# A change to a kernel

A Trainium2 kernel in Tile. Each change is traced through the code before it is run; then its result is given, and at the end why.

## The inputs

From the reference program:

~~~python
D_MODEL = 1024
BATCH = 1
SEQ = 128
DEPTH = 1
DEC_BATCH = 1
DEC_SEQ = 1024
PAST_LEN = 128
GRID_W = 64
N_DIR = 2
RWKV_HEADS = 8
RWKV_HEAD_DIM = 64
RWKV_WIDTH = RWKV_HEADS * RWKV_HEAD_DIM
DECAY_LORA = 64
ICLR_LORA = 64
GATE_LORA = 128
MLSTM_HEADS = 4
MLSTM_HEAD_DIM = 128
MLSTM_WIDTH = MLSTM_HEADS * MLSTM_HEAD_DIM
MLSTM_CHUNK = 64
D_FF = 2816
RMS_EPS = 1e-6
RWKV_GN_EPS = 64e-5
MLSTM_GN_EPS = 1e-5
DECAY_SCALE = 0.606531
RWKV_COLS = 3 * RWKV_WIDTH + N_DIR * DECAY_LORA + N_DIR * ICLR_LORA + GATE_LORA
MLSTM_COLS = 4 * MLSTM_WIDTH + 2 * N_DIR * MLSTM_HEADS
GATE_COLS = 2 * D_MODEL
IN_COLS = RWKV_COLS + MLSTM_COLS + GATE_COLS
kernel_name = 'bidir_rwkv7_mlstm_prefix_dit_step'
_first_inputs = setup_inputs
_narrow_inputs = setup_inputs
~~~

The reference program's inputs, by name, type and shape:

~~~text
x_prompt: float32 [1, 128, 1024]
x_sample: float32 [1, 1024, 1024]
c: float32 [1, 1024]
state_rwkv: float32 [1, 1, 2, 8, 64, 64]
state_mlstm_C: float32 [1, 1, 2, 4, 128, 128]
state_mlstm_n: float32 [1, 1, 2, 4, 128]
state_mlstm_m: float32 [1, 1, 2, 4]
c_ctx: float32 [1024]
ada_w: float32 [1, 1024, 6144]
ada_b: float32 [1, 6144]
norm_g: float32 [1, 4, 1024]
w_in: float32 [1, 1024, 6032]
rwkv_mu: float32 [1, 1920]
rwkv_w0: float32 [1, 2, 512]
rwkv_w_up: float32 [1, 2, 64, 512]
rwkv_a0: float32 [1, 2, 512]
rwkv_a_up: float32 [1, 2, 64, 512]
rwkv_g_up: float32 [1, 128, 512]
rwkv_kk_scale: float32 [1, 512]
rwkv_k_a: float32 [1, 512]
rwkv_r_k: float32 [1, 8, 64]
rwkv_lnx_g: float32 [1, 512]
rwkv_lnx_b: float32 [1, 512]
mlstm_conv: float32 [1, 3, 3, 1024]
mlstm_gate_b: float32 [1, 2, 2, 4]
mlstm_gn_g: float32 [1, 512]
w_branch_rwkv: float32 [1, 512, 1024]
w_branch_mlstm: float32 [1, 512, 1024]
w_out: float32 [1, 1024, 1024]
ffn_up: float32 [1, 1024, 5632]
ffn_conv: float32 [1, 3, 3, 2816]
ffn_conv_b: float32 [1, 2816]
ffn_down: float32 [1, 2816, 1024]
~~~

## The kernel

This version passes the check below. Parts that the changes do not touch are left out, as marked.

~~~python
from contextlib import ExitStack
import numpy as np
import concourse.bass as bass
import concourse.tile as tile
from concourse import mybir
F32 = mybir.dt.float32
F32R = mybir.dt.float32r
AF = mybir.ActivationFunctionType
ALU = mybir.AluOpType
PSUM = bass.MemoryType.PSUM
DRAM = bass.MemoryType.DRAM
T = 1152
NB = 9
G3 = 384
D = 1024
LC = 64
NCH = 18
DECAY = 0.606531
DFF = 2816
NFB = 22
BIG = 1.0e30
PARAM_ROWS = [
# ... lines 23 to 42 left out
def tile_kernel(tc, A, O, dbg=None, stop=None):
    with ExitStack() as ctx:
        _body(tc, ctx, A, O, dbg or {}, stop)
def _body(tc, ctx, A, O, dbg, stop):
    nc = tc.nc
    class Ordered:
        def __init__(self, eng):
            self.eng, self.on = eng, False
        def __getattr__(self, name):
            f = getattr(self.eng, name)
            return (lambda *a, **k: tc.keep_in_program_order(f(*a, **k))) if self.on else f
    v, s, gp, pe, sy = (Ordered(e) for e in (nc.vector, nc.scalar, nc.gpsimd, nc.tensor, nc.sync))
    pdma, adma, wdma = gp.dma_start, s.dma_start, s.dma_start
    def dma(*a):
        return sy.dma_start(*a)
    def pinned(it):
        for e in (v, s, gp, sy):
            e.on = True
        next(it)
        for e in (v, s, gp, sy):
            e.on = False
    dpool = ctx.enter_context(tc.tile_pool(name="dram", bufs=1, space=DRAM))
    def dram(name, shape):
        if name in dbg:
            return dbg[name]
        return dpool.tile(list(shape), F32, name=name)
    def pool(name, bufs, stack=None):
        return (stack or ctx).enter_context(tc.tile_pool(name=name, bufs=bufs))
    cst = pool("cst", 1)
    actp = pool("actp", 1)
    rings = {}
    pst = [ExitStack()]
    def banks(**kw):
        pst[0].close()
        pst[0] = ExitStack()
        for nm, n in kw.items():
            rings[nm] = pst[0].enter_context(tc.tile_pool(name=nm, bufs=n, space=PSUM))
    def psg(shape, name="pg"):
        return rings["pg"].tile(shape, F32, tag="pg", name=name)
    def pss(shape, name="ps"):
        return rings["ps"].tile(shape, F32, tag="ps", name=name)
    def psf(shape, name="pf"):
        return rings["pf"].tile(shape, F32, tag="pf", name=name)
    ctx.callback(lambda: pst[0].close())
    banks(pg=3, ps=5)
    def xrows(b):
        return A["x_prompt"][0] if b == 0 else A["x_sample"][0][128 * (b - 1):128 * b]
# ... lines 90 to 120 left out
    cr = crp.tile([128, 8, 2], F32, name="cr")
# ... lines 122 to 124 left out
    def load_x(b):
        xt = xp.tile([128, D], F32, name="xt", tag="xt", bufs=NB)
        dma(xt, xrows(b))
        xts.append(xt)
    ident = cst.tile([128, 128], F32, name="ident")
# ... lines 130 to 132 left out
    sel = cst.tile([128, 2], F32, name="sel")
# ... lines 134 to 137 left out
    eps6 = cst.tile([128, 1], F32, name="eps6")
    gp.memset(eps6, 1e-6)
    mhalf = cst.tile([128, 8], F32, name="mhalf")
    gp.memset(mhalf, -0.5)
    par = cst.tile([128, 512], F32, name="par")
# ... lines 143 to 170 left out
    load_params(0, 1, pdma, prow.tile([128, 128], F32, name="prow"))
    prow2 = prow.tile([128, 384], F32, name="prow2")
    def P(nm, i=0, n=1):
        return par[:, off[nm] + i:off[nm] + i + n]
    ones = cst.tile([128, 128], F32, name="ones")
    gp.memset(ones, 1.0)
    blk = cst.tile([128, 128], F32, name="blk")
# ... lines 178 to 180 left out
    msk = cst.tile([128, 2, 128], F32, name="msk")
# ... lines 182 to 190 left out
    AS = [actp.tile([128, 2, 8, G3], F32R, name=f"act{g}") for g in range(3)]
    modT = cst.tile([128, 48, 2], F32, name="modT")
    sc = cst.tile([128, 8, 32], F32, name="sc")
# ... lines 194 to 196 left out
    def mod_cols(c0, n, parts, aw_, rowpool, ps_):
# ... lines 198 to 208 left out
        row = rowpool.tile([128, n], F32, name="mrow", tag="mrow", bufs=1)
# ... lines 210 to 219 left out
    def ng(i):
        return P("norm_g", 8 * i, 8).unsqueeze(2).to_broadcast([128, 8, 2])
    def make_scale(name, blk0, i, plus):
        t_ = cst.tile([128, 8, 2], F32, name=name)
        v.scalar_tensor_tensor(t_, modT[:, blk0:blk0 + 8, :], plus, ng(i), op0=ALU.add, op1=ALU.mult)
        return t_
    def rows_out(i, src):
        for c in range(2):
            dma(grd[i, c].rearrange("(k p) -> p k", p=128), src[:, :, c])
    def rows_in(i, tiles):
        for c, t_ in enumerate(tiles):
            dma(t_, grd[i, c:c + 1, :].to_broadcast([128, D]))
        return tiles
    sc1 = cst.tile([128, 8, 2], F32, name="sc1")
    sh1 = modT[:, 0:8, :]
    wa2 = A["ada_w"][0][:, 0:2 * D].rearrange("(p k) (a n) -> p k a n", k=8, a=2)
    def mods1(f):
        aw = awp.tile([128, 8, 2, 128], F32, name="aw")
        dma(aw, wa2[:, :, :, 128 * f:128 * f + 128])
        pm = pss([128, 256], "pmod")
        for k in range(8):
            j = 32 * (k % 4)
            pe.matmul(pm[j:j + 32], sc[:, k, :], aw[:, k].rearrange("p a n -> p (a n)"), start=(k < 4),
                      stop=(k >= 4), tile_position=(0, j))
        row = crp.tile([128, 256], F32, name="mrow", tag="mrow", bufs=3)
        s.activation(row, pm, AF.Copy)
        return row
    def mods1b(f, row):
        pt = pss([128, 2, 2], "pmt")
        for j in range(2):
            pe.matmul(pt[:, j, :], row[:, 128 * j:128 * j + 128], sel, start=True, stop=True)
        v.tensor_tensor(modT[:, f:f + 9:8, :], pt, par[:, off["ada_b"] + f:off["ada_b"] + f + 9:8].unsqueeze(2)
                        .to_broadcast([128, 2, 2]), op=ALU.add)
        v.scalar_tensor_tensor(sc1[:, f, :], modT[:, 8 + f, :], 1.0, P("norm_g", f).to_broadcast([128, 2]),
                               op0=ALU.add, op1=ALU.mult)
    def rstd_of(src, dst, eps, n):
        s.activation(dst, src, AF.Sqrt, bias=eps[:src.shape[0]], scale=1.0 / n)
        v.reciprocal(dst, dst)
    ssx = crp.tile([128, NB], F32, name="ssx")
    def norm_x(g):
        g3 = slice(3 * g, 3 * g + 3)
        for b in range(3 * g, 3 * g + 3):
            sq = xp.tile([128, D], F32, name="sq", tag="sq", bufs=2)
            if g == 1:
                v.scalar_tensor_tensor(sq, xts[b], 1.0, xts[b], op0=ALU.mult, op1=ALU.mult,
                                       accum_out=ssx[:, b:b + 1])
            else:
                s.activation(sq, xts[b], AF.Square, accum_out=ssx[:, b:b + 1])
        rstd_of(ssx[:, g3], ssx[:, g3], eps6, D)
        for b in range(3 * g, 3 * g + 3):
            v.tensor_scalar(xts[b], xts[b], ssx[:, b:b + 1], None, op0=ALU.mult)
    def mod_x(g, fs=range(8)):
        for f in fs:
# ... lines 273 to 276 left out
            hf = xp.tile([128, 3, 128], F32, name="hf0", tag="hf0", bufs=4)
# ... lines 278 to 292 left out
    def stage():
        return zst[0].tile([128, T], F32, name="zraw", tag="zraw")
    nsplit = [0]
    def split_w(srcs, nk, ncol, pool_=None, tag="w", bufs=2):
        raw = wp.tile([128, nk, ncol], F32, name="wraw", tag="wlo", bufs=4)
# ... lines 298 to 301 left out
        if pool_ is None:
            hi = wp.tile([128, nk, ncol], F32R, name="whi", tag="whi", bufs=2)
            lo = wp.tile([128, nk, ncol], F32R, name="wlo", tag="wlo", bufs=4)
        else:
            hi = pool_.tile([128, nk, ncol], F32R, name="whi", tag=tag + "hi", bufs=bufs)
            lo = pool_.tile([128, nk, ncol], F32R, name="wlo", tag=tag + "lo", bufs=bufs)
# ... lines 308 to 310 left out
    def kp(src):
        return src.rearrange("(k p) n -> p k n", p=128)
    PARTS = ((0, 0), (0, 1), (1, 0))
    def mm_split(out, wt, at, nk):
        i, last = 0, 3 * nk - 1
        for (hw, ha) in PARTS:
            for k in range(nk):
                pe.matmul(out, wt(hw, k), at(ha, k), start=(i == 0), stop=(i == last))
                i += 1
    def gemm_part(w2, g, evac, ncol=128, nk=8, ps_=None):
        pt = (ps_ or psg)([128, G3])
        mm_split(pt[:ncol], lambda h, k: w2[h][:, k, :], lambda h, k: AS[g][:, h, k, :], nk)
        evac(g, pt)
    def gemm_block(src, evac, nk=8, ncol=128, ps_=None):
        w2 = split_w([kp(src)], nk, ncol)
        for g in range(3):
            gemm_part(w2, g, evac, ncol, nk, ps_)
    w_in = A["w_in"][0]
    WL = cst.tile([128, NCH, 2, 4], F32, name="WL")
    hmu = cst.tile([128, 15], F32, name="hmu")
    omu = cst.tile([128, 15], F32, name="omu")
    v.tensor_scalar(hmu, P("rwkv_mu", 0, 15), 0.5, None, op0=ALU.mult)
    v.tensor_scalar(omu, P("rwkv_mu", 0, 15), -1.0, 1.0, op0=ALU.mult, op1=ALU.add)
    oka = cst.tile([128, 4], F32, name="oka")
    SEG = ((0, 128), (128, T))
    def zr_evac(i, raw, dst):
        def evac(g, pt):
            s.activation(raw[:, G3 * g:G3 * g + G3], pt, AF.Copy)
            s.activation(dst[:, G3 * g:G3 * g + G3], pt, AF.Identity, scale=omu[:, i:i + 1])
        return evac
    def zr_shift(i, raw, dst):
        for a, b in SEG:
            v.scalar_tensor_tensor(dst[:, a + 1:b], raw[:, a:b - 1], hmu[:, i:i + 1], dst[:, a + 1:b],
                                   op0=ALU.mult, op1=ALU.add)
            v.scalar_tensor_tensor(dst[:, a:b - 1], raw[:, a + 1:b], hmu[:, i:i + 1], dst[:, a:b - 1],
                                   op0=ALU.mult, op1=ALU.add)
    def zr_block(i, dst):
        raw = stage()
        gemm_block(w_in[:, 128 * i:128 * i + 128], zr_evac(i, raw, dst))
        zr_shift(i, raw, dst)
# ... lines 351 to 353 left out
    rws = [xp.tile([128, T], F32, name=f"raw{i}") for i in (12, 13)]
# ... lines 355 to 378 left out
        for (w2, _), pt in zip(first, pts):
# ... lines 380 to 382 left out
    for (_, ev), pt in zip(first, pts):
# ... lines 384 to 403 left out
    rst = pp.tile([128, 6, LC], F32, name="rst")
    gp.memset(rst, 1.0)
    gp.memset(rst[:, :, 0:1], 0.0)
    def stack(x, name):
        xs = []
        for d in range(2):
            r, q = slice(64 * d, 64 * d + 64), slice(64 - 64 * d, 128 - 64 * d)
            xd = pp.tile([128, T], F32R, name=f"{name}{d}")
            s.activation(xd[r], x[r], AF.Copy)
            v.tensor_tensor(xd[q], x[r], xd[r].bitcast(F32), op=ALU.subtract)
            xs.append(xd)
        return xs
# ... lines 416 to 423 left out
    def solve(r, d, e, spare=None):
        NI = 96
        q = slice(NI * r, NI * r + NI)
        edma = pdma if e is gp else dma
        Lf = sp.tile([NI, 1024], F32, name="La", tag="L", bufs=3)
        Xf = sp.tile([NI, 1024], F32, name="Lb", tag="L", bufs=3) if spare is None else spare[:NI, :1024]
        edma(Lf, Ad[d, q])
        L = Lf.rearrange("n (j i) -> n j i", i=32)
        X = Xf.rearrange("n (i c) -> n i c", c=32)
        e.memset(Xf, 0.0)
        e.memset(Xf[:, 0:1024:33], 1.0)
        tmp = sp.tile([NI, 256], F32, name="tmp", tag="tmp", bufs=2)
# ... lines 436 to 446 left out
    def zg(f, ps_=None):
        sg = stage()
        def evac(g, pt):
            s.activation(sg[:, G3 * g:G3 * g + G3], pt, AF.Tanh, scale=0.5)
        gemm_block(w_in[:, 3984 + 128 * f:4112 + 128 * f], evac, ps_=ps_)
        adma(sgz[f], sg)
    def zm_gates(_):
        gt = stage()
        gb = pp.tile([16, 1], F32, name="gb")
        dma(gb, A["mlstm_gate_b"].rearrange("l a d h -> (l a d h)").unsqueeze(1))
        def evac(g, pt):
            s.activation(gt[:16, G3 * g:G3 * g + G3], pt[:16], AF.Identity, bias=gb)
        gemm_block(w_in[:, 3968:3984], evac, ncol=16)
        adma(gtd, gt[:16])
    def zm_o(f):
        so = stage()
        def evac(g, pt):
            s.activation(so[:, G3 * g:G3 * g + G3], pt, AF.Sigmoid)
        gemm_block(w_in[:, 3456 + 128 * f:3584 + 128 * f], evac)
        adma(sod[:, :, f, :].rearrange("b p t -> p b t"), so.rearrange("p (b t) -> p b t", t=128))
    def zm_v(f):
        vf = stage()
        def evac(g, pt):
            s.activation(vf[:, G3 * g:G3 * g + G3], pt, AF.Copy)
# ... lines 471 to 479 left out
    def zm_qk(f):
        raw = stage()
        acc = qap.tile([128, T], F32, name="qacc")
        def evac(g, pt):
            s.activation(raw[:, G3 * g:G3 * g + G3], pt, AF.Copy)
            s.activation(acc[:, G3 * g:G3 * g + G3], pt, AF.Copy, scale=P("mlstm_conv", 8 * 4 + f))
        gemm_block(w_in[:, 1920 + 128 * f:2048 + 128 * f], evac)
        for _ in conv_taps(v, raw, acc, lambda t: P("mlstm_conv", 8 * t + f)):
            pass
        s.activation(acc, acc, AF.Silu)
        adma(qkd[:, :, f, :].rearrange("b p t -> p b t"), acc.rearrange("p (b t) -> p b t", t=128))
    def wl_pos(d, g):
        if d == 0:
            return [(slice(6 * g, 6 * g + 6), slice(0, 6), None)]
        if g == 0:
            return [(slice(0, 2), slice(0, 2), -1), (slice(14, 18), slice(2, 6), -1)]
        return [(slice(14 - 6 * g + 0, 20 - 6 * g), slice(0, 6), -1)]
    FILL = [[(zm_o, 0), (zm_qk, 0), (zm_gates, 0), (zm_qk, 1)],
# ... lines 498 to 501 left out
    for p in range(4):
        pc = slice(128 * p, 128 * p + 128)
        wraw = stage()[:, 0:512]
        wup = [pp.tile([128, 4, 128], F32R, name=f"wup{i}", tag=f"wup{i}") for i in range(2)]
# ... lines 506 to 512 left out
        kt = pp.tile([128, T], F32, name="kt", tag="kt")
        zr_block(4 + p, kt)
        rt = pp.tile([128, T], F32, name="rt", tag="rt")
        zr_block(p, rt)
        vt = pp.tile([128, T], F32, name="vt", tag="vt")
        zr_block(8 + p, vt)
        kk = pp.tile([128, T], F32, name="kk", tag="kk")
        sq = pp.tile([128, T], F32, name="sqk", tag="zmisc")
# ... lines 521 to 529 left out
        kds = pp.tile([128, T], F32, name="kds", tag="kds")
        rf = rst.rearrange("p c t -> p (c t)")
        for d in range(2):
            Am = pp.tile([128, NCH, LC], F32, name="Am", tag="zmisc")
            cs_ = pp.tile([128, T], F32, name="cs", tag="cs")
            at_ = pp.tile([128, T], F32, name="at", tag="at")
# ... lines 536 to 545 left out
            for g in range(3):
# ... lines 547 to 555 left out
                KR = tp.tile([128, 6, 2, LC], F32, name="KR", tag="KR")
                BK = tp.tile([128, 6, 2, LC], F32, name="BK", tag="BK")
# ... lines 558 to 594 left out
            if p == 3 and d == 1:
                solve(2, d, v, pp.tile([128, T], F32, name="Lb", tag="kk"))
            elif p > 0:
                solve(p - 1, d, gp)
            if d == 0:
                fill = iter(FILL[p])
                fn, f = next(fill)
                fn(f)
        vst = pp.tile([128, NB, 128], F32, name="vst", tag="zmisc")
# ... lines 604 to 625 left out
        def load(f):
            w2s[f] = split_w([kp(w_in[:, 3984 + 128 * f:4112 + 128 * f])], 8, 128)
# ... lines 628 to 644 left out
    def fill(n):
        for _ in range(n):
            next(zq, None)
    banks(pg=2, ps=3, pf=3)
    zsc.close()
# ... lines 650 to 652 left out
    ysum = yhp.tile([128, NCH, 4, 64], F32, name="ysum", tag="yh")
    mk = pool("mk", 1, mpc)
    gT = [mk.tile([128, 128], F32, name=f"gT{i}") for i in range(3)]
    decb = mk.tile([128, 72], F32, name="decb")
# ... lines 657 to 659 left out
    TTs = [[ysp.tile([128, 4, 2, LC], F32, name=f"TT{d}{i}") for i in range(2)] for d in range(2)]
    ABs = [[ysp.tile([128, 4, 2, LC], F32, name=f"AB{d}{i}") for i in range(2)] for d in range(2)]
# ... lines 662 to 668 left out
    ORDER = [(0, 1), (1, 0)] + [(2 + i, 17 - i) for i in range(16)]
    HP = [(p, h, slice(64 * h, 64 * h + 64)) for p in range(4) for h in range(2)]
    def new_suv(n):
        suv = cp.tile([128, 2, 2, 2, 4, LC], F32, name="suv", tag="suv", bufs=2)
        for d in range(2):
            c = ORDER[n][d]
            for h in range(2):
                r = slice(64, 128) if h == 0 else slice(0, 64)
                src = Vd[h, c * LC:c * LC + LC].rearrange("t p n -> t (p n)")
                pdma(suv[r, d, h].rearrange("t x p n -> t x (p n)"),
                     src.unsqueeze(1).to_broadcast([64, 2, 4 * LC]))
        return suv
    def state_load():
        st = rp.tile([128, 2, 4, 64], F32, name="st0", tag="yt")
        for d in range(2):
            dma(st[:, d], A["state_rwkv"][0, 0, d].rearrange("(p h) i j -> (h i) p j", h=2))
        return st
    def init_state(st, suv):
        if st is None:
            for h in range(2):
                gp.memset(suv[64 * h:64 * h + 64, :, h, 0], 0.0)
            return
        pt = pss([128, 2, 4, 64], "pst")
        for d in range(2):
            for p, h, hr in HP:
                pe.matmul(pt[hr, d, p, :], st[hr, d, p, :], ident[hr, hr], start=True, stop=True)
        for h in range(2):
            hr = slice(64 * h, 64 * h + 64)
            v.tensor_copy(suv[hr, :, h, 0], pt[hr])
    class Front:
        pass
    def loads(n, d):
        c = ORDER[n][d]
        q = Front()
        q.KA = cp.tile([128, 4, 2, 128], F32, name="KA", tag="KA", bufs=4)
# ... lines 704 to 706 left out
        q.BK = cp.tile([128, 4, 128], F32, name="BKs", tag="BKs")
# ... lines 708 to 710 left out
        q.XN = cp.tile([128, 4, 32], F32, name="XN", tag="XN", bufs=4)
# ... lines 712 to 720 left out
    def scores(n, d, q):
# ... lines 722 to 729 left out
        q.A0 = cp.tile([128, 4, 32], F32, name="A0", tag="A0")
# ... lines 731 to 739 left out
        q.BT = cp.tile([128, 4, 128], F32, name="BT", tag="BT", bufs=3)
        s.activation(q.BT, pt, AF.Copy)
    def merge(qs):
        HT = cp.tile([128, 4, 32], F32, name="HT", tag="HT")
# ... lines 744 to 764 left out
    def back(n, qs, suv, suv_next, parts):
# ... lines 766 to 769 left out
        Pm = cp.tile([128, 2, 4, LC], F32, name="Pm", tag="Pm", bufs=1)
        s.activation(Pm, pt, AF.Copy, scale=-1.0)
        next(parts)
        pt = pss([128, 2, 4, LC], "pU")
        for d, q in enumerate(qs):
# ... lines 775 to 777 left out
        s.activation(suv[64:128, :, 1, 1], pt[64:128], AF.Copy)
        next(parts)
        pn = pss([128, 2, 4, LC], "pN")
        for d, q in enumerate(qs):
# ... lines 782 to 784 left out
        sn = cp.tile([128, 2, 4, LC], F32, name="sn", tag="sn2", bufs=1)
# ... lines 786 to 790 left out
        py = pss([128, 2, 4, LC], "pY")
# ... lines 792 to 795 left out
        for d in range(2):
# ... lines 797 to 800 left out
            else:
                v.tensor_tensor(ysum[:, c], py[:, d], ysum[:, c], op=ALU.add)
        next(parts)
        return sn
    def finish_ctx(sn):
        pt = pss([128, 2, 4, 64], "pfs")
        for d in range(2):
            for p, h, hr in HP:
                pe.matmul(pt[hr, d, p, :], sn[hr, d, p, :], ident[hr, hr], start=True, stop=True)
        so = rp.tile([128, 2, 4, 64], F32, name="so", tag="yt")
        v.tensor_copy(so, pt)
        for d in range(2):
            dma(O["s_rwkv"][0, 0, d].rearrange("(p h) i j -> (h i) p j", h=2), so[:, d])
    gup = rp.tile([128, 512], F32, name="gup", bufs=1)
    dma(gup, A["rwkv_g_up"][0])
    def rpost(b):
        bs = slice(128 * b, 128 * b + 128)
        y = ysum[:, 2 * b:2 * b + 2].rearrange("t c p n -> t (c p) n")
        sgd = rp.tile([128, 128], F32, name="sgd2", tag="sgd2", bufs=2)
        dma(sgd, sgdd[:, bs])
        mu = rp.tile([128, 8], F32, name="ymu", tag="ymu", bufs=2)
# ... lines 822 to 824 left out
        sq = rp.tile([128, 8, 64], F32, name="sqy", tag="bon")
        s.activation(sq, y, AF.Square)
        va = rp.tile([128, 8], F32, name="yva", tag="yva", bufs=2)
# ... lines 828 to 832 left out
        bon = rp.tile([128, 4, 128], F32, name="bon", tag="bon")
# ... lines 834 to 846 left out
        yt = rp.tile([128, 4, 128], F32, name="yt", tag="yt")
# ... lines 848 to 854 left out
    def gates():
        gi = mg.tile([128, 128], F32, name="gi")
        gf = mg.tile([128, 128], F32, name="gf")
        gp.memset(gi, 0.0)
        gp.memset(gf, 0.0)
        for d in range(2):
            for t_, o in ((gi, 0), (gf, 8)):
                dma(t_[64 * d:64 * d + 36], gtd[o + 4 * d:o + 4 * d + 4].rearrange("h (c t) -> (h c) t", t=128))
        yield
        bb = mg.tile([128, 128], F32, name="bb")
# ... lines 865 to 870 left out
        GG = mg.tile([128, 128], F32, name="GG")
        bG = mg.tile([128, 2], F32, name="bG")
# ... lines 873 to 884 left out
        for d in range(2):
            rr = mg.tile([4, NB, 2], F32, name=f"rr{d}")
            dma(rr, red[d].rearrange("(h c) x -> h c x", c=NB))
            rrs.append(rr)
            m0 = mg.tile([4, 1], F32, name=f"m0{d}")
# ... lines 890 to 892 left out
        for d, (rr, m0) in enumerate(zip(rrs, m0s)):
            mm = mg.tile([4, NB + 2], F32, name=f"mm{d}")
            mpv = mg.tile([4, NB], F32, name=f"mpv{d}")
# ... lines 896 to 907 left out
        mc = mg.tile([128, 1], F32, name="mc")
# ... lines 909 to 912 left out
        mx = mg.tile([128, 1], F32, name="mx")
# ... lines 914 to 919 left out
        LSC = -0.5 * float(np.log(128.0))
        mcs = mg.tile([128, 1], F32, name="mcs")
# ... lines 922 to 924 left out
        dc = mg.tile([128, 1], F32, name="dc")
# ... lines 926 to 932 left out
        yield
        for i, (t_, o) in enumerate(zip((gg, em, gg), gT)):
            pt = psf([128, 128], "pgt")
            pe.transpose(pt, t_, ident)
            if i == 0:
                v.tensor_scalar(o, pt, LSC, None, op0=ALU.add)
# ... lines 939 to 944 left out
    def between(n):
# ... lines 946 to 956 left out
        m = merge(qs)
        next(m)
        if due:
            due.pop(0)()
        fill(2)
        next(m)
        yield
    POST = {1: 0, 11: 4, 12: 5, 13: 3, 14: 6, 15: 2, 16: 7}
# ... lines 965 to 969 left out
    for _ in merge(fr[0]):
        pass
    suv = new_suv(0)
    init_state(None, suv)
    gate, due = gates(), []
    pe.on = True
    for n in range(len(ORDER)):
# ... lines 977 to 985 left out
        if n in POST:
            r = rpost(POST[n])
            next(r)
            due.append(lambda r=r: next(r))
        if n in (3, 4, 5, 6, 8, 10):
            pinned(gate)
# ... lines 992 to 997 left out
    mbig = mf.tile([128, 2, 128], F32, name="mbig", bufs=1)
# ... lines 999 to 1007 left out
    h0 = mp.tile([128, 4, 128], F32, name="h0", tag="h0", bufs=1)
    hsum = []
    seen, Ss = set(), {}
    def hs_of(c):
        if c == 0:
            return h0
        if not hsum:
            hsum.append(yhp.tile([128, NB - 1, 4, 128], F32, name="hsum", tag="yh"))
        return hsum[0][:, c - 1]
    def pair(name):
        return pss([128, 2, 512], name)[:, :, 0:260].rearrange("p q (j n) -> p q j n", n=130)
    def cols(t_, d, c):
        return t_[:, 64 * d:64 * d + 36].rearrange("p (h c) -> p h c", c=NB)[:, :, c]
    class Chunk:
        pass
    def mload(d, c):
        q = Chunk()
        q.d, q.c, q.vx = d, c, None
        q.qk = mp.tile([128, 8, 128], F32, name="qk", tag="qk", bufs=3)
        dma(q.qk, qkd[c])
        q.MI = mp.tile([128, 2, 4, 128], F32, name="MI", tag="MI", bufs=4)
        for x in range(2):
            src = Mrd[x, d].rearrange("(h c) t -> h c t", c=NB)[:, c, :]
            dma(q.MI[:, x], src.unsqueeze(0).to_broadcast([128, 4, 128]))
        return q
    def values(q, dma_):
        q.vx = mp.tile([128, 4, 130], F32, name="vx", tag="vx", bufs=2)
        dma_(q.vx[:, :, 0:128], vmd[q.c])
        gp.memset(q.vx[:, :, 128:129], 1.0)
    def mfront(q):
# ... lines 1038 to 1044 left out
        if c not in Ss:
# ... lines 1046 to 1048 left out
            Ss[c] = mp.tile([128, 4, 128], F32, name="S", tag="S", bufs=8)
# ... lines 1050 to 1053 left out
        q.kw = mp.tile([128, 4, 128], F32, name="kw", tag="kw", bufs=2)
# ... lines 1055 to 1058 left out
    def mback(q, CN):
        d, c = q.d, q.c
        CN2 = mp.tile([128, 4, 130], F32, name="CN", tag=f"CN{d}")
# ... lines 1062 to 1072 left out
        den = mp.tile([128, 2, 2], F32, name="den", tag="den")
# ... lines 1074 to 1091 left out
    def mfinish(c):
        h3 = hs_of(c)
        mu = mf.tile([128, 4], F32, name="mu", tag="mu")
        v.tensor_reduce(mu, h3, axis=mybir.AxisListType.X, op=ALU.add)
        v.tensor_scalar(mu, mu, -1.0 / 128, None, op0=ALU.mult)
        sq = mf.tile([128, 4, 128], F32, name="sqm", tag="sqm")
        va = mf.tile([128, 4], F32, name="va", tag="va")
# ... lines 1099 to 1104 left out
        so = mf.tile([128, 4, 128], F32, name="som", tag="sqm")
# ... lines 1106 to 1115 left out
    def state(d, cn=None, nr=None):
        CN = mp.tile([128, 4, 130], F32, name="CN", tag=f"CN{d}")
# ... lines 1118 to 1128 left out
    def state_loads(d):
        cn = mf.tile([128, 4, 128], F32, name="cn0", tag="sqm")
        adma(cn, A["state_mlstm_C"][0, 0, d].rearrange("h v k -> v h k"))
        nr = mf.tile([4, 128], F32, name="nr0", tag="nr0")
        adma(nr, A["state_mlstm_n"][0, 0, d])
        return cn, nr
    def state_out(d, CN):
        pt = psf([128, 4, 128], "pmo")
        for h in range(4):
            pe.transpose(pt[:, h, :], CN[:, h, 0:128], ident)
        co = mf.tile([128, 4, 128], F32, name="co", tag="sqm")
        v.tensor_copy(co, pt)
        dma(O["s_C"][0, 0, d].rearrange("h v k -> v h k"), co)
        pt = psf([4, 128], "pmo2")
        pe.transpose(pt, CN[:, :, 128], ident)
        no = mf.tile([4, 128], F32, name="no", tag="nr0")
        v.tensor_copy(no, pt)
        dma(O["s_n"][0, 0, d], no)
    MORD = [(0, 0)] + [(1 + i, 8 - i) for i in range(8)]
    SEQ = [(d, cc[d]) for cc in MORD for d in range(2)]
# ... lines 1149 to 1153 left out
    rps = [rpost(b) for b in (1, 8)]
    next(rps[0])
    for q in qs[0:2]:
        mfront(q)
    next(rps[1])
    fill(2)
    fins, half = [], []
    for i, (d, c) in enumerate(SEQ):
# ... lines 1162 to 1165 left out
        if i < 2:
            next(rps[i])
            sts[d] = state(d, *sts[d])
        for m in half:
            next(m)
        half = fins[0:1]
        del fins[0:1]
        for m in half:
            next(m)
        if i + 2 < len(SEQ):
            mfront(qs[i + 2])
# ... lines 1177 to 1183 left out
    for m in half:
        next(m)
    for m in fins:
        next(m)
        fill(2)
        next(m)
    pe.on = False
    if stop == "ym":
# ... lines 1192 to 1196 left out
    with tc.tile_pool(name="br", bufs=1) as bp, tc.tile_pool(name="brl", bufs=2) as bl:
        ys = [bp.tile([128, 2, 4, T], F32R, name="y2" + nm) for nm in "mr"][::-1]
        def load_y(y2, src, dma_):
            for k in range(4):
                dma_(y2[:, 1, k].bitcast(F32), src[k])
                s.activation(y2[:, 0, k], y2[:, 1, k].bitcast(F32), AF.Copy)
                v.tensor_tensor(y2[:, 1, k], y2[:, 1, k].bitcast(F32), y2[:, 0, k].bitcast(F32), op=ALU.subtract)
# ... lines 1204 to 1209 left out
        for f in range(8):
# ... lines 1211 to 1213 left out
            for i in range(2):
                t_ = bl.tile([128, T], F32, name=f"sg{i}", tag="sg", bufs=3)
                dma(t_, sgz[8 * i + f])
                sgs.append(t_)
            for g in range(3):
                gs = slice(G3 * g, G3 * g + G3)
                for i in range(2):
# ... lines 1221 to 1223 left out
                    if i == 0 and g < 2:
                        next(mods)
                m = sgs[0][:, gs]
                gp.tensor_tensor(m, m, sgs[1][:, gs], op=ALU.add)
# ... lines 1228 to 1244 left out
    TH = 288
    X = {}
    def quarter(t_, i):
        return t_[:, 4 * TH * i:4 * TH * i + 4 * TH].rearrange("p (k t) -> p k t", t=TH)
    def f32(ap):
        return ap.bitcast(F32)
    def x_load(c, q, t, dst):
        o = 2 * TH * c + TH * t
        dma(f32(dst), h2d[q][:, :, o:o + TH])
    def x_split(c, nm, raw, hi, lo):
        s.activation(hi, f32(raw), AF.Copy)
        v.tensor_tensor(lo, f32(raw), f32(hi), op=ALU.subtract)
        X[nm, c] = (hi, lo)
    def x_tmp():
        return xap.tile([128, T], F32, name="xs", tag="ua").rearrange("p (k t) -> p k t", t=TH)
    def x_sub(e, out, a, b):
        e.tensor_tensor(out, f32(a), f32(b), op=ALU.subtract)
        return out
    def modulate(xh, b):
        c = 0 if b == 0 else 1
        for q in range(2):
            pt = (pss if b < NB - 1 else psg)([128, 4, 128], "ptx")
            for j in range(4):
                f = 4 * q + j
                pe.transpose(pt[:, j, :], xh[:, 128 * f:128 * f + 128], ident)
            if q == 0 or b == NB - 1:
                hf = wt.tile([128, 4, 128], F32, name="hf", tag="hf", bufs=1)
            else:
                hf = wp.tile([128, 8, 128], F32, name="hf", tag="whi", bufs=2)[:, 0:4]
            for j in range(4):
                f = 4 * q + j
                if j % 2:
                    s.activation(hf[:, j, :], pt[:, j, :], AF.Identity, scale=sc2[:, f, c:c + 1],
                                 bias=sh2[:, f, c:c + 1])
                else:
                    v.tensor_scalar(hf[:, j, :], pt[:, j, :], sc2[:, f, c:c + 1], sh2[:, f, c:c + 1],
                                    op0=ALU.mult, op1=ALU.add)
            dma(h2d[q][:, :, 128 * b:128 * b + 128], hf)
    with tc.tile_pool(name="wo", bufs=1) as wop:
        gr = rows_in(0, [wop.tile([128, D], F32, name=f"grow{c}") for c in range(2)])
        wo2 = [split_w([A["w_out"][0][128 * k:128 * k + 128].unsqueeze(1)], 1, D, wop, f"wo{k}", 1) for k in range(8)]
        def wo_mm(pts, blocks):
            for k in range(8):
                for b in blocks:
                    g, o = divmod(b, 3)
                    for q in range(2):
                        for i, (ha, hw) in enumerate(((0, 0), (0, 1), (1, 0))):
                            pe.matmul(pts[b][q], AS[g][:, ha, k, 128 * o:128 * o + 128],
                                      wo2[k][hw][:, 0, 512 * q:512 * q + 512], start=(k == 0 and i == 0),
                                      stop=(k == 7 and i == 2))
        aw_ = lambda: wp.tile([128, D], F32, name="aw", tag="wlo", bufs=4)
        for blocks in ((0, 1),) + tuple((b,) for b in range(2, NB)):
            pts = {b: [psg([128, 512], "pwo") for q in range(2)] for b in blocks}
            wo_mm(pts, blocks)
            for b in blocks:
                c = 0 if b == 0 else 1
                ob = wt.tile([128, D], F32, name="ob", tag="wox")
                xt = wt.tile([128, D], F32, name="xt2", tag="xt2")
                dma(xt, xrows(b))
                ss = wt.tile([128, 2], F32, name="sso", tag="sso")
                for q in range(2):
                    pt = pts[b][q]
                    s.activation(ob[:, 512 * q:512 * q + 512], pt, AF.Square, accum_out=ss[:, q:q + 1])
                    v.tensor_tensor(ob[:, 512 * q:512 * q + 512], pt, gr[c][:, 512 * q:512 * q + 512], op=ALU.mult)
                rs = wt.tile([128, 1], F32, name="rso", tag="rso")
                v.tensor_tensor(rs, ss[:, 0:1], ss[:, 1:2], op=ALU.add)
                rstd_of(rs, rs, eps6, D)
                v.scalar_tensor_tensor(xt, ob, rs, xt, op0=ALU.mult, op1=ALU.add)
                dma(x1d[b], xt)
                s2 = wt.tile([128, 1], F32, name="s2o", tag="s2o")
                s.activation(ob, xt, AF.Square, accum_out=s2)
                rstd_of(s2, s2, eps6, D)
                v.tensor_scalar(ob, xt, s2, None, op0=ALU.mult)
                if b < NB - 1:
                    modulate(ob, b)
                    for _ in mod_cols(128 * (40 + b), 128, (8,), aw_, wt, pss):
                        pass
            if b == 5:
                x0 = actp.tile([128, 6144], F32R, name="x0", tag="act0")
                x1 = actp.tile([128, 6144], F32R, name="x1", tag="act1")
                r11, r12, r21, r22, x22l = (quarter(x0, i) for i in range(5))
                x11h, x11l, x21h, x21l, x22h = (quarter(x1, i) for i in range(5))
                for q, t, r in ((0, 0, r11), (1, 0, r21), (0, 1, r12), (1, 1, r22)):
                    x_load(0, q, t, r)
                x_split(0, "X11", r11, x11h, x11l)
                x_split(0, "X21", r21, x21h, x21l)
                x_split(0, "X22", r22, x22h, x22l)
                ta = x_sub(gp, x_tmp(), r12, r11)
                tb = x_sub(gp, x_tmp(), r22, ta)
        rows_out(1, make_scale("g2", 40, 3, 0.0))
    if stop == "h2":
        return
    up, down = A["ffn_up"][0], A["ffn_down"][0]
    banks(pg=8)
    fx = pool("fx", 1, fst)
    x2 = actp.tile([128, 6144], F32R, name="x2", tag="act2")
    xb = [quarter(x2, 4)] + [quarter(fx.tile([128, 4 * TH], F32R, name=f"xb{i}"), 0) for i in range(13)]
    def x_rest(c, ta, tb, raw, his):
        r11, r12, r21, r22 = raw
        x_split(c, "T1", ta, his[0], r11)
        tc_ = x_sub(v, x_tmp(), r22, r12)
        x_split(c, "T2", tb, his[1], r22)
        td = x_sub(v, tb, tb, r21)
        x_split(c, "T3", tc_, his[2], r12)
        x_split(c, "T4", td, his[3], r21)
    q11, q12, q21, q22 = xb[4:8]
    def x_mid():
        x_load(1, 0, 0, q11)
        x_load(1, 1, 0, q21)
        x_split(1, "X11", q11, xb[1], xb[2])
        x_split(1, "X21", q21, xb[3], xb[8])
        x_rest(0, ta, tb, (r11, r12, r21, r22), [quarter(x2, i) for i in range(4)])
    def x_late():
        x_load(1, 0, 1, q12)
        x_load(1, 1, 1, q22)
        x_split(1, "X22", q22, xb[9], xb[10])
        ta = x_sub(v, x_tmp(), q12, q11)
        tb = x_sub(v, x_tmp(), q22, ta)
        x_rest(1, ta, tb, (q11, q12, q21, q22), [xb[0]] + xb[11:14])
    PROD = ("P1", "P2", "P6", "P7", "P4", "P5", "P3")
    XOP = dict(P1="X11", P2="X21", P6="T2", P7="T3", P4="T4", P5="T1", P3="X22")
    units = [(i, m, c) for c in range(2) for i in range(2) for m in ("P1", "P2")]
    units += [(0, m, 0) for m in PROD[2:]] + [(1, "P6", 0)] + [(0, m, 1) for m in PROD[2:]] + [(1, "P6", 1)]
    units += [(1, m, c) for m in PROD[3:] for c in range(2)]
    units += [(i, m, c) for i in range(2, NFB) for m in PROD for c in range(2)]
    LATE = (1, 5, 9, 13, 17, 21)
    KO = [i for i in range(NFB) if i not in LATE] + list(LATE)
    order, last_of, first_of = [], {}, {}
    for n, (i, m, c) in enumerate(units):
        if (i, m) not in first_of:
            first_of[i, m] = n
            order.append((i, m))
        last_of[i, m] = n
    raws, HLs, s1s, nloaded, nhl = {}, {}, {}, [0], [0]
    def w_load():
        i = nloaded[0]
        nloaded[0] += 1
        ra, rv = (wp.tile([128, 8, 128], F32, name="wraw", tag="wlo", bufs=4) for _ in range(2))
        dma(ra, kp(up[:, 128 * i:128 * i + 128]))
        dma(rv, kp(up[:, DFF + 128 * i:DFF + 128 * i + 128]))
        raws[i] = (ra[:, 0:4], ra[:, 4:8], rv[:, 0:4], rv[:, 4:8])
    def hl():
        n = nhl[0]
        nhl[0] += 1
        p_, tag = ((wp, "whi"), (wt, "wox"), (wt, "xt2"))[n % 3]
        t_ = p_.tile([128, 1024], F32R, name="hl", tag=tag, bufs=2)
        return t_.rearrange("p (x k n) -> p x k n", x=2, k=4)
    def w_split(i, m):
        a11, a12, a21, a22 = raws[i]
        if m == "P6":
            s1s[i] = wt.tile([128, 4, 128], F32, name="s1", tag="hf", bufs=1)
            gp.tensor_tensor(s1s[i], a21, a22, op=ALU.add)
            gp.tensor_tensor(a21, a11, a21, op=ALU.subtract)
            v.tensor_tensor(a11, s1s[i], a11, op=ALU.subtract)
            v.tensor_tensor(a12, a12, a11, op=ALU.subtract)
        s1 = s1s.get(i)
        src = dict(P1=a11, P2=a12, P6=a11, P7=a21, P4=a22, P5=s1, P3=a12)[m]
        w = hl()
        s.activation(w[:, 0], src, AF.Copy)
        v.tensor_tensor(w[:, 1], src, f32(w[:, 0]), op=ALU.subtract)
        HLs[i, m] = w
    def conv_of(i, raw, val, ua):
        s.activation(ua, raw, AF.Identity, scale=P("ffn_conv", 22 * 4 + i), bias=P("ffn_conv_b", i))
        yield
        for _ in conv_taps(v, raw, ua, lambda t: P("ffn_conv", 22 * t + i)):
            yield
        s.activation(ua, ua, AF.Silu)
        gp.tensor_tensor(val, val, ua, op=ALU.mult)
        pdma(f2d[KO.index(i)], val)
        yield
    with tc.tile_pool(name="cv", bufs=2) as cv:
        def cvt(name):
            return (xap if name == "ua" else cv).tile([128, T], F32, name=name, tag=name)
        acts, vals = {}, {}
        def unit(i, m, c):
            w, x = HLs[i, m], X[XOP[m], c]
            t1 = slice(2 * TH * c, 2 * TH * c + TH)
            t2 = slice(2 * TH * c + TH, 2 * TH * c + 2 * TH)
            pt = psg([128, TH], "pu")
            n = 0
            for hw, hx in PARTS:
                for k in range(4):
                    pe.matmul(pt, w[:, hw, k], x[hx][:, k], start=(n == 0), stop=(n == 11))
                    n += 1
            if m == "P1" and c == 0:
                acts[i] = cvt("uraw")
            if m == "P7" and c == 0:
                vals[i] = cvt("uval")
            act, val = acts[i], vals.get(i)
            if m == "P1":
                s.activation(act[:, t2], pt, AF.Copy)
            elif m == "P2":
                v.tensor_tensor(act[:, t1], pt, act[:, t2], op=ALU.add)
            elif m == "P6":
                v.tensor_tensor(act[:, t2], pt, act[:, t2], op=ALU.add)
            elif m == "P7":
                v.tensor_tensor(val[:, t2], pt, act[:, t2], op=ALU.add)
            elif m == "P4":
                v.tensor_tensor(val[:, t1], val[:, t2], pt, op=ALU.subtract)
            elif m == "P5":
                v.tensor_tensor(val[:, t2], pt, val[:, t2], op=ALU.add)
                v.tensor_tensor(act[:, t2], pt, act[:, t2], op=ALU.add)
            else:
                v.tensor_tensor(act[:, t2], pt, act[:, t2], op=ALU.add)
        def conv(i):
            yield from conv_of(i, acts.pop(i), vals.pop(i), cvt("ua"))
        def put_off(i):
            dma(latd[LATE.index(i), 0], acts.pop(i))
            dma(latd[LATE.index(i), 1], vals.pop(i))
            yield
        SWEEPS = ((0, 4), (4, 3), (7, 2))
        NS = 15
        fgs = {}
        def f_group(sw, j):
            n = min(6, NFB - 6 * j)
            b0, nb = SWEEPS[sw]
            t_ = actp.tile([128, 2, 6, 512], F32R, name="fg", tag=f"act{(1, 0, 2, 1)[j]}")
            ts = slice(128 * b0, 128 * b0 + 128 * nb)
            for o in range(0, n, 2):
                hi, lo = (t_[:, x, o:o + 2, 0:128 * nb] for x in range(2))
                dma(f32(lo), f2d[6 * j + o:6 * j + o + 2, :, ts].rearrange("k p t -> p k t"))
                s.activation(hi, f32(lo), AF.Copy)
                v.tensor_tensor(lo, f32(lo), f32(hi), op=ALU.subtract)
                yield
            fgs[sw, j] = t_
        def wd_split(k, hi=None, lo=None):
            raw = wp.tile([128, D], F32, name="wraw", tag="wlo", bufs=4)
            dma(raw, down[128 * KO[k]:128 * KO[k] + 128])
            if hi is None:
                hi = wp.tile([128, D], F32R, name="whi", tag="whi", bufs=2)
                lo = wp.tile([128, D], F32R, name="wlo", tag="wlo", bufs=4)
            s.activation(hi, raw, AF.Copy)
            v.tensor_tensor(lo, raw, f32(hi), op=ALU.subtract)
            return hi, lo
        pe.on = True
        conving, ns, wds = None, 0, {}
        w_load()
        w_load()
        for u, (i, m, c) in enumerate(units):
            if u == 4:
                modulate(ob, NB - 1)
                x_mid()
            while ns < len(order) and (ns < 4 if u < 4 else first_of[order[ns]] <= u + 9) and \
                    (ns < 6 or last_of[order[ns - 6]] < u):
                w_split(*order[ns])
                ns += 1
                j = nloaded[0]
                if j < NFB and all((j - 2, p_) in HLs for p_ in PROD):
                    w_load()
            if u == 8:
                x_late()
            unit(i, m, c)
            if conving:
                next(conving, None)
            if (m, c) == ("P3", 1):
                if conving:
                    for _ in conving:
                        pass
                conving = (put_off if i in LATE else conv)(i)
            if i == NFB - 1 and c == 1 and m == "P6":
                g0 = f_group(0, 0)
                next(g0)
            if i == NFB - 1 and c == 1 and m == "P4":
                wds[0] = wd_split(0)
        for _ in conving:
            pass
        wds[1] = wd_split(1)
        for _ in g0:
            pass
    fst.close()
    banks(pg=8)
    with tc.tile_pool(name="fd", bufs=1) as fd, tc.tile_pool(name="fo", bufs=2) as fo:
        gr = rows_in(1, [fd.tile([128, D], F32, name=f"grow{c}") for c in range(2)])
        res = {}
        def late_convs():
            for j, i in enumerate(LATE):
                raw, val = (fo.tile([128, T], F32, name=nm, tag=nm) for nm in ("lraw", "lval"))
                dma(raw, latd[j, 0])
                dma(val, latd[j, 1])
                yield from conv_of(i, raw, val, fd.tile([128, T], F32, name="lua", tag="lua"))
        late = late_convs()
        def out_half(b, q, pt, ob, ss):
            qs = slice(512 * q, 512 * q + 512)
            s.activation(ob[:, qs], pt, AF.Square, accum_out=ss[:, q:q + 1])
            v.tensor_tensor(ob[:, qs], pt, gr[min(b, 1)][:, qs], op=ALU.mult)
        def out_norm(b, x, ob, ss):
            out = O["y_prompt"][0] if b == 0 else O["y_sample"][0][128 * (b - 1):128 * b]
            rs = ss[:, 2:3]
            s.activation(rs, ss[:, 1:2], AF.Sqrt, bias=ss[:, 0:1], scale=1.0 / D)
            v.reciprocal(rs, rs)
            for q in range(2):
                qs = slice(512 * q, 512 * q + 512)
                v.scalar_tensor_tensor(x[:, qs], ob[:, qs], rs, x[:, qs], op0=ALU.mult, op1=ALU.add)
                (dma, adma)[q](out[:, qs], x[:, qs])
        def down_mm(pt, sw, k, o, q, w, first, last):
            j, kk = divmod(k, 6)
            f = fgs[sw, j]
            for i, (hw, hf) in enumerate(PARTS):
                pe.matmul(pt, f[:, hf, kk, 128 * o:128 * o + 128], w[hw][:, 512 * q:512 * q + 512],
                          start=(first and i == 0), stop=(last and i == 2))
        def w_next(sw, k):
            if k < NS:
                wds[k] = wd_split(k)
            elif sw == 0:
                res[k] = wd_split(k, *(fd.tile([128, D], F32R, name=f"wr{x}{k}") for x in range(2)))
        for sw, (b0, nb) in enumerate(SWEEPS):
            pd = [[psg([128, 512], "pfd") for q in range(2)] for o in range(nb)]
            no = NFB - 3 if sw == 0 else NS
            for k in range(no):
                if k in (2, 7, 13):
                    for _ in f_group(sw, (k + 4) // 5):
                        pass
                if k + 2 < NFB:
                    w_next(sw, k + 2)
                w = wds.pop(k) if k < NS else res[k]
                for o in range(nb):
                    for q in range(2):
                        down_mm(pd[o][q], sw, k, o, q, w, k == 0, False)
                for _ in range(5):
                    next(late, None)
            if sw == 0:
                w_next(sw, NFB - 1)
            for o in range(nb):
                b = b0 + o
                if o == nb - 2 and sw < 2:
                    for k in range(2):
                        w_next(sw + 1, k)
                x = fo.tile([128, D], F32, name="x", tag="x")
                dma(x, x1d[b])
                ob = fo.tile([128, D], F32, name="ob", tag="ob")
                ss = fo.tile([128, 3], F32, name="sso", tag="sso")
                for q in range(2):
                    for k in range(no, NFB):
                        down_mm(pd[o][q], sw, k, o, q, res[k], False, k + 1 == NFB)
                    out_half(b, q, pd[o][q], ob, ss)
                    if q == 0:
                        v.tensor_scalar(ss[:, 0:1], ss[:, 0:1], 1.0 / D, 1e-6, op0=ALU.mult, op1=ALU.add)
                out_norm(b, x, ob, ss)
            if sw < 2:
                for _ in f_group(sw + 1, 0):
                    pass
        pe.on = False
_INS = ['x_prompt', 'x_sample', 'c', 'state_rwkv', 'state_mlstm_C', 'state_mlstm_n', 'state_mlstm_m', 'c_ctx',
        'ada_w', 'ada_b', 'norm_g', 'w_in', 'rwkv_mu', 'rwkv_w0', 'rwkv_w_up', 'rwkv_a0', 'rwkv_a_up',
        'rwkv_g_up', 'rwkv_kk_scale', 'rwkv_k_a', 'rwkv_r_k', 'rwkv_lnx_g', 'rwkv_lnx_b', 'mlstm_conv',
        'mlstm_gate_b', 'mlstm_gn_g', 'w_branch_rwkv', 'w_branch_mlstm', 'w_out', 'ffn_up', 'ffn_conv',
        'ffn_conv_b', 'ffn_down']
_OUTS = [("y_prompt", (1, 128, 1024)), ("y_sample", (1, 1024, 1024)), ("s_rwkv", (1, 1, 2, 8, 64, 64)),
         ("s_C", (1, 1, 2, 4, 128, 128)), ("s_n", (1, 1, 2, 4, 128)), ("s_m", (1, 1, 2, 4))]
def kernel(**inputs):
    import concourse.bacc as bacc
    from concourse.bass_utils import run_bass_kernel_spmd
    nc = bacc.Bacc("TRN2", target_bir_lowering=False, num_devices=1)
    arrays, A = {}, {}
    for name in _INS:
        a = np.ascontiguousarray(inputs[name])
        arrays[f"in_{name}"] = a
        A[name] = nc.dram_tensor(f"in_{name}", a.shape, mybir.dt.from_np(a.dtype), kind="ExternalInput").ap()
    O = {n: nc.dram_tensor(n, sh, F32, kind="ExternalOutput").ap() for n, sh in _OUTS}
    with tile.TileContext(nc) as tc:
        tile_kernel(tc, A, O)
    r = run_bass_kernel_spmd(nc, [arrays], core_ids=[0])
    return tuple(r.results[0][n] for n, _ in _OUTS)
~~~

## The check

Each version is built for the chip and then run in the instruction-level simulator with its race detector on. The run must end, and the outputs must be finite and agree with the reference within bounds. A version can fail by a data race, a semaphore race, a deadlock, NaN or inf, wrong values, a read of memory that it has not written, or a refusal by the build. The simulator fills memory that was never written with NaN and refuses most reads of bytes that still belong to an earlier tile. Tile gives a tile its slot at its first write; tiles of one tag take their slots in the order in which the code first writes them, while other ready work may be reordered; a deadlock over slots is found when the kernel is built.

## Change 1, to the kernel above

~~~diff
--- before.py
+++ after.py
@@ -1458,7 +1458,7 @@
         def f_group(sw, j):
             n = min(6, NFB - 6 * j)
             b0, nb = SWEEPS[sw]
-            t_ = actp.tile([128, 2, 6, 512], F32R, name="fg", tag=f"act{(1, 0, 2, 1)[j]}")
+            t_ = actp.tile([128, 2, 6, 512], F32R, name="fg", tag=f"act{(1, 0, 2)[(4 * sw + j) % 3]}")
             ts = slice(128 * b0, 128 * b0 + 128 * nb)
             for o in range(0, n, 2):
                 hi, lo = (t_[:, x, o:o + 2, 0:128 * nb] for x in range(2))
@@ -1560,13 +1560,17 @@
                 for o in range(nb):
                     for q in range(2):
                         down_mm(pd[o][q], sw, k, o, q, w, k == 0, False)
-                for _ in range(5):
+                for _ in range(3 + k % 2):
                     next(late, None)
+            for _ in late:
+                pass
             if sw == 0:
                 w_next(sw, NFB - 1)
             for o in range(nb):
                 b = b0 + o
                 if o == nb - 2 and sw < 2:
+                    for _ in f_group(sw + 1, 0):
+                        pass
                     for k in range(2):
                         w_next(sw + 1, k)
                 x = fo.tile([128, D], F32, name="x", tag="x")
@@ -1580,9 +1584,6 @@
                     if q == 0:
                         v.tensor_scalar(ss[:, 0:1], ss[:, 0:1], 1.0 / D, 1e-6, op0=ALU.mult, op1=ALU.add)
                 out_norm(b, x, ob, ss)
-            if sw < 2:
-                for _ in f_group(sw + 1, 0):
-                    pass
         pe.on = False
 _INS = ['x_prompt', 'x_sample', 'c', 'state_rwkv', 'state_mlstm_C', 'state_mlstm_n', 'state_mlstm_m', 'c_ctx',
         'ada_w', 'ada_b', 'norm_g', 'w_in', 'rwkv_mu', 'rwkv_w0', 'rwkv_w_up', 'rwkv_a0', 'rwkv_a_up',
~~~

### Trace

1. The diff, in order.
 - Hunk 1: the tag of `fg` in `f_group` changes from `(1, 0, 2, 1)[j]` to `(1, 0, 2)[(4 * sw + j) % 3]`; pool `actp`, bufs 1, tags act0, act1, act2.
 - Hunk 2a: `next(late, None)` runs `3 + k % 2` times per k instead of 5; touches `lraw`, `lval`, `lua`, and DRAM `f2d`.
 - Hunk 2b: `for _ in late: pass` is added after the k loop of each sweep.
 - Hunk 2c: `f_group(sw + 1, 0)` moves to `o == nb - 2`, before the two `w_next` calls; hunk 3 removes it after the o loop.

2. Tags by hand, with n = 4*sw + j. Sweep 0: act1, act0, act2, act1, the same as before. Sweep 1: n=4..7 gives act0, act2, act1, act0. Sweep 2: n=8..11 gives act2, act1, act0, act2. Group n therefore replaces group n-3. Each tile is 2*6*512 = 6144 elements, as are `x0`, `x1`, `x2`, so no slot grows.

3. Could the moved call wait on a group still being read? `f_group(1, 0)` is n=4 and replaces n=1, which is (0,1), rows k=6..11. Sweep 0 has `no = NFB - 3` = 19, so k=6..11 are all read in the k loop, before the o loop. For sweep 1, `no = NS` = 15; n=8 replaces n=5, again j=1 and k=6..11, below 15. The tail k=15..21 reads j=2 and j=3 only, which n=4 and n=8 leave alone. No slot cycle arises.

4. Next trips: in sweep 1, k=2 loads (1,1), n=5, over n=2 (rows 12..17), whose last reads in sweep 0 precede it in program order. k=7 loads n=6 over n=3, whose tail reads are also earlier. k=13 loads n=7 over n=4, read at k=0..5. `fgs` is keyed by (sw, j), so `down_mm` finds the right tile. This place closes. With nb = 4, 3, 2 the written width 128*nb covers every `128 * o + 128` read.

5. Now the producer of `f2d`. `KO = [i ... not in LATE] + list(LATE)` puts the six late units at positions 16..21. `put_off` sends their data to `latd`, and only `late_convs` writes their rows, through `pdma(f2d[KO.index(i)], val)` just before the final yield of `conv_of`. Loads in sweep 0 are `f_group(sw, (k + 4) // 5)`: k=2 gives j=1 (rows 6..11), k=7 gives j=2 (rows 12..17), k=13 gives j=3 (rows 18..21). Those loads stand at the top of the trip, before that trip's `next(late)`.

6. How many steps have been taken by then? Old: 35 before k=7, 65 before k=13. New: k=0..6 gives 3+4+3+4+3+4+3 = 24; k=0..12 gives seven threes and six fours, 21 + 24 = 45.

7. How many are needed? `conv_of` yields once after the center tap, once per yield of `conv_taps`, and once after `pdma`. The body of `conv_taps` is left out. Its coefficients are `22 * t + i` with the center at t=4, which matches a nine-tap kernel with eight others; one yield per tap would make ten steps per conv, two convs 20 and six convs 60. The old 65 before k=13 covers 60, and 24 before k=7 still covers rows 16 and 17. The new 45 completes four convs, rows 16..19, and leaves the fifth halfway. Only if `conv_taps` yielded five times or fewer would 45 be enough.

8. At k=13, `f_group(0, 3)` has n=4 rows: o=0 reads `f2d[18:20]`, written; o=2 reads `f2d[20:22]`, not yet written by any earlier instruction. Does the added drain help? It stands after the k loop, past k=18, so any write it makes would follow the read in program order; the dependency then makes the write wait for the read, never the reverse. There is no second load of (0,3).

9. Where do those bytes go? `s.activation(hi, ...)` and the subtraction carry them into `hi` and `lo`, then `down_mm` with k=20 and 21 in the tail of sweep 0 accumulates them into every bank of blocks 0..3. `f2d` rows 20 and 21 were never written, so they hold NaN, and `y_prompt` and the first `y_sample` rows become NaN. An earlier-tile refusal is less likely.

10. Weighing: tag rotation and the moved load hold. The slower pace starves the last two late rows, on every schedule, given one yield per tap. The forecast is NaN from unwritten `f2d` rows; the residual doubt is the unseen yield count.

Verdict before the run: it produces NaN or inf (chance of passing: 9 in 100).

### Result

The version produced NaN or inf.

~~~text
NonfiniteError: f2d_91 has 131072 nan elements, 100%
~~~

## Trying a fix

Step 8 found it. The 131072 elements of `f2d_91` are 2 × 128 × 512, one load of two rows over all of sweep 0's columns; at 100% NaN it fits `f2d[20:22]`. The late convolutions must be drained before the load at k=13, as the change's own drain comes too late.

~~~diff
--- before.py
+++ after.py
@@ -1552,4 +1552,7 @@
             no = NFB - 3 if sw == 0 else NS
             for k in range(no):
+                if k == 13:
+                    for _ in late:
+                        pass
                 if k in (2, 7, 13):
                     for _ in f_group(sw, (k + 4) // 5):
@@ -1563,6 +1566,4 @@
                 for _ in range(3 + k % 2):
                     next(late, None)
-            for _ in late:
-                pass
             if sw == 0:
                 w_next(sw, NFB - 1)
~~~

All six late rows are now written before `f_group(0, 3)` reads rows 18 to 21. Rows 16 and 17 likely need 20 steps, and 24 stand before k=7. The slower pace, tag rotation and moved load stay. The drain only reuses `lraw`, `lval` and `lua` in program order and allocates nothing new. The remaining doubt is the left-out yield count and a fault in the rotation that the NaN hid. Chance of passing: 92 in 100.

The patched version passed the check.

The run confirms that draining `late` before the k=13 load removes the NaN; the patched version was not run on a chip. The patch cures the fault. It keeps `3 + k % 2` only up to k=12, then takes the last 15 steps in one burst instead of spreading them over later trips. The forecast's 20 steps for rows 16 and 17 rested on left-out lines. Restoring `range(5)` would also mend it, but would undo the slower pace.

## Why change 1 failed

The rule is the code's program order: a row of `f2d` has to be written by an earlier instruction than the load that reads it, because where the load stands first in the code, the dependency makes the write wait for the read and never the reverse. Before the change the pace alone protected these rows: 65 steps stood before the load, and 60 suffice. A chip would be harmed too, since it would multiply whatever bytes the DRAM held.

The trace in hindsight. The forecast was right. Steps 6 to 8 decided it, and their counts hold when recounted.

Step 7 guessed eight yields in the left-out body of `conv_taps`. The runs fix the count: the first kernel's pass allows at most ten steps per conv, and row 20 still unwritten after 45 steps needs at least ten. Step 9's spread of NaN into `y_prompt` was not reached, because the report already names `f2d_91`.

The rotated tags and the earlier `f_group(sw + 1, 0)` of steps 2 to 4 remain in the patched version, which passed with them in the simulator; no run tested either alone.

To carry over. When a change slows an interleaved generator that produces DRAM rows, count its steps before each load of those rows; a drain placed after the load cannot supply it.
